# A change to a kernel

A Trainium2 kernel in Tile for eight cores. Each change is traced through the code before it is run; then its result is given, and at the end why.

## The reference

~~~python
import jax, jax.numpy as jnp
from jax import lax
import numpy as np
D_MODEL = 2048
BATCH = 1
SEQ = 256
DEPTH = 1
SCONV_DIM = D_MODEL // 2
CONV_K = 3
POOL_DIM = D_MODEL // 2
POOL_WINDOWS = (2, 4, 8, 16)
POOL_GROUPS = len(POOL_WINDOWS)
POOL_GROUP_DIM = POOL_DIM // POOL_GROUPS
ATT_HEADS = 8
HEAD_DIM = 128
ATT_DIM = ATT_HEADS * HEAD_DIM
MOBA_BLOCK = 256
MOBA_TOPK = 3
QUERY_CHUNK = 32
N_BRANCH = 3
IN_DIM = 3 * SCONV_DIM + POOL_DIM + 3 * ATT_DIM + N_BRANCH * D_MODEL
D_FF = 5632
RMS_EPS = 1e-6
kernel_name = 'hybrid_conv_pool_moba_macaron'
def rmsnorm(x, g):
    xf = x.astype(jnp.float32)
    y = xf * lax.rsqrt(jnp.mean(xf * xf, axis=-1, keepdims=True) + RMS_EPS)
    return (y * g.astype(jnp.float32)).astype(x.dtype)
def swiglu(h, w_in, w_out):
    a, b = jnp.split(h @ w_in, 2, axis=-1)
    return (jax.nn.silu(a) * b) @ w_out
def short_conv_mixer(a_b, a_c, a_x, conv_w):
    u = a_c * a_x
    s = u.shape[1]
    up = jnp.pad(u, ((0, 0), (CONV_K - 1, 0), (0, 0)))
    conv = sum(conv_w[j] * up[:, j:j + s] for j in range(CONV_K))
    return a_b * conv
def causal_pool_mixer(p, pool_w, pool_scale):
    b, s, _ = p.shape
    pf = p.astype(jnp.float32).reshape(b, s, POOL_GROUPS, POOL_GROUP_DIM)
    cs = jnp.cumsum(pf, axis=1)
    t1 = jnp.arange(1, s + 1, dtype=jnp.float32)
    outs = []
    for g, w in enumerate(POOL_WINDOWS):
        c = cs[:, :, g]
        prev = jnp.pad(c, ((0, 0), (w, 0), (0, 0)))[:, :s]
        mean = (c - prev) / jnp.minimum(t1, float(w))[None, :, None]
        outs.append(mean - pf[:, :, g])
    d = jnp.stack(outs, axis=2).astype(p.dtype)
    y = jnp.einsum('bsgc,gcd->bsgd', d, pool_w).reshape(b, s, POOL_DIM)
    return y * pool_scale
def moba_attention(q, k, v):
    b, s, _ = q.shape
    nb = -(-s // MOBA_BLOCK)
    sp = nb * MOBA_BLOCK
    n_sel = min(MOBA_TOPK, nb)
    def heads(z):
        return z.reshape(b, s, ATT_HEADS, HEAD_DIM).transpose(0, 2, 1, 3)
    qh = heads(q)
    pad = ((0, 0), (0, 0), (0, sp - s), (0, 0))
    kh = jnp.pad(heads(k), pad)
    vh = jnp.pad(heads(v), pad)
    kb = kh.reshape(b, ATT_HEADS, nb, MOBA_BLOCK, HEAD_DIM)
    vb = vh.reshape(b, ATT_HEADS, nb, MOBA_BLOCK, HEAD_DIM)
    kbar = jnp.mean(kb.astype(jnp.float32), axis=3)
    slopes = jnp.exp2(-(8.0 / ATT_HEADS) * jnp.arange(1, ATT_HEADS + 1, dtype=jnp.float32))
    scale = HEAD_DIM ** -0.5
    blk_ids = jnp.arange(nb)
    key_off = jnp.arange(MOBA_BLOCK)
    gather = jax.vmap(jax.vmap(lambda tab, idx: tab[idx]))
    def chunk(c):
        start = c * QUERY_CHUNK
        qc = lax.dynamic_slice_in_dim(qh, start, QUERY_CHUNK, axis=2)
        t = (start + jnp.arange(QUERY_CHUNK)).astype(jnp.float32)
        own = start // MOBA_BLOCK
        gate = jnp.einsum('bhqd,bhnd->bhqn', qc.astype(jnp.float32), kbar)
        gate = jnp.where(blk_ids < own, gate, -jnp.inf)
        _, sel = lax.top_k(gate, n_sel)
        valid = jnp.arange(n_sel) < own
        k_sel = gather(kb, sel)
        v_sel = gather(vb, sel)
        s_sel = jnp.einsum('bhqd,bhqjkd->bhqjk', qc, k_sel).astype(jnp.float32) * scale
        pos_sel = (sel[..., None] * MOBA_BLOCK + key_off).astype(jnp.float32)
        s_sel = s_sel - slopes[:, None, None, None] * (t[:, None, None] - pos_sel)
        s_sel = jnp.where(valid[:, None], s_sel, -jnp.inf)
        k_own = lax.dynamic_slice_in_dim(kh, own * MOBA_BLOCK, MOBA_BLOCK, axis=2)
        v_own = lax.dynamic_slice_in_dim(vh, own * MOBA_BLOCK, MOBA_BLOCK, axis=2)
        s_own = jnp.einsum('bhqd,bhkd->bhqk', qc, k_own).astype(jnp.float32) * scale
        dist = t[:, None] - (own * MOBA_BLOCK + key_off).astype(jnp.float32)[None, :]
        s_own = jnp.where(dist >= 0, s_own - slopes[:, None, None] * dist, -jnp.inf)
        scores = jnp.concatenate(
            [s_sel.reshape(b, ATT_HEADS, QUERY_CHUNK, n_sel * MOBA_BLOCK), s_own], axis=-1)
        pr = jax.nn.softmax(scores, axis=-1).astype(v.dtype)
        p_sel = pr[..., :n_sel * MOBA_BLOCK].reshape(b, ATT_HEADS, QUERY_CHUNK, n_sel, MOBA_BLOCK)
        p_own = pr[..., n_sel * MOBA_BLOCK:]
        return (jnp.einsum('bhqjk,bhqjkd->bhqd', p_sel, v_sel)
                + jnp.einsum('bhqk,bhkd->bhqd', p_own, v_own))
    out = lax.map(chunk, jnp.arange(s // QUERY_CHUNK))
    return out.transpose(1, 0, 3, 2, 4).reshape(b, s, ATT_DIM)
def hybrid_mixer(h, w_in, conv_w, conv_w_out, pool_w, pool_scale, pool_w_out, attn_w_out, w_out):
    b, s, _ = h.shape
    proj = h @ w_in
    splits = np.cumsum([SCONV_DIM, SCONV_DIM, SCONV_DIM, POOL_DIM, ATT_DIM, ATT_DIM, ATT_DIM]).tolist()
    a_b, a_c, a_x, p, q, k, v, g = jnp.split(proj, splits, axis=-1)
    y_a = short_conv_mixer(a_b, a_c, a_x, conv_w) @ conv_w_out
    y_b = causal_pool_mixer(p, pool_w, pool_scale) @ pool_w_out
    y_c = moba_attention(q, k, v) @ attn_w_out
    gates = jax.nn.sigmoid(g.astype(jnp.float32)).astype(h.dtype).reshape(b, s, N_BRANCH, D_MODEL)
    merged = gates[:, :, 0] * y_a + gates[:, :, 1] * y_b + gates[:, :, 2] * y_c
    return merged @ w_out
def setup_float32(seed: int = 0) -> dict:
    key = jax.random.key(0)
    ks = jax.random.split(key, 20)
    f32 = jnp.float32
    def w(k, shape, fan_in):
        return jax.random.normal(k, shape, f32) * (fan_in ** -0.5)
    def gain(k, shape, noise):
        return 1.0 + noise * jax.random.normal(k, shape, f32)
    L = DEPTH
    return {
        'x': jax.random.normal(ks[0], (BATCH, SEQ, D_MODEL), f32),
        'ffn1_norm': gain(ks[1], (L, D_MODEL), 0.05),
        'ffn1_w_in': w(ks[2], (L, D_MODEL, 2 * D_FF), D_MODEL),
        'ffn1_w_out': w(ks[3], (L, D_FF, D_MODEL), D_FF),
        'mix_norm': gain(ks[4], (L, D_MODEL), 0.05),
        'mix_w_in': w(ks[5], (L, D_MODEL, IN_DIM), D_MODEL),
        'conv_w': w(ks[6], (L, CONV_K, SCONV_DIM), CONV_K),
        'conv_w_out': w(ks[7], (L, SCONV_DIM, D_MODEL), SCONV_DIM),
        'pool_w': w(ks[8], (L, POOL_GROUPS, POOL_GROUP_DIM, POOL_GROUP_DIM), POOL_GROUP_DIM),
        'pool_scale': gain(ks[9], (L, POOL_DIM), 0.1),
        'pool_w_out': w(ks[10], (L, POOL_DIM, D_MODEL), POOL_DIM),
        'attn_w_out': w(ks[11], (L, ATT_DIM, D_MODEL), ATT_DIM),
        'mix_w_out': w(ks[12], (L, D_MODEL, D_MODEL), D_MODEL),
        'ffn2_norm': gain(ks[13], (L, D_MODEL), 0.05),
        'ffn2_w_in': w(ks[14], (L, D_MODEL, 2 * D_FF), D_MODEL),
        'ffn2_w_out': w(ks[15], (L, D_FF, D_MODEL), D_FF),
        'final_norm': gain(ks[16], (D_MODEL,), 0.05),
    }
def reference_float32(x, ffn1_norm, ffn1_w_in, ffn1_w_out, mix_norm, mix_w_in, conv_w, conv_w_out,
              pool_w, pool_scale, pool_w_out, attn_w_out, mix_w_out, ffn2_norm, ffn2_w_in,
              ffn2_w_out, final_norm):
    for l in range(DEPTH):
        x = x + 0.5 * swiglu(rmsnorm(x, ffn1_norm[l]), ffn1_w_in[l], ffn1_w_out[l])
        x = x + hybrid_mixer(rmsnorm(x, mix_norm[l]), mix_w_in[l], conv_w[l], conv_w_out[l],
                             pool_w[l], pool_scale[l], pool_w_out[l], attn_w_out[l], mix_w_out[l])
        x = x + 0.5 * swiglu(rmsnorm(x, ffn2_norm[l]), ffn2_w_in[l], ffn2_w_out[l])
    return rmsnorm(x, final_norm)
_drawn_inputs = setup_float32
def setup_float32(seed=0):
    import zlib
    import numpy as np
    out = dict(_drawn_inputs(seed))
    spreads = {}
    factors = {'ffn2_norm': 3.404}
    for name, (base, spread) in spreads.items():
        noise = np.random.default_rng([zlib.crc32(name.encode()), seed]).standard_normal(out[name].shape)
        drawn = base * np.exp(spread * noise) if base else spread * noise
        out[name] = __import__('jax').numpy.asarray(drawn.astype(out[name].dtype))
    for name, factor in factors.items():
        out[name] = (out[name] * factor).astype(out[name].dtype)
    return out
def setup_inputs():
    return {k: jnp.asarray(v).astype(jnp.bfloat16) for k, v in setup_float32(0).items()}
def reference(**inputs):
    out = reference_float32(**{k: v.astype(jnp.float32) for k, v in inputs.items()})
    return jax.tree.map(lambda v: v.astype(jnp.bfloat16), out)
~~~

## The kernel

This version passes the check below. Parts that the changes do not touch are left out, as marked.

~~~python
import numpy as np
import ml_dtypes
import concourse.bass as bass
from concourse import mybir
from concourse.masks import make_identity
BF = mybir.dt.bfloat16
F32 = mybir.dt.float32
I32 = mybir.dt.int32
ACT = mybir.ActivationFunctionType
ALU = mybir.AluOpType
AX = mybir.AxisListType
ALL8 = ("core_a", "core_b", "hbm")
GROUPS = [list(range(8))]
EPS = 1e-6
WINDOW = 2.5
WINDOW_FIRST = 3.0
WINDOW_LAST = 2.1
WINDOW_D2 = 2.3
def input_shard_spec():
    return {
        "ffn1_w_out": (None, ALL8, None),
        "ffn2_w_out": (None, None, ALL8),
# ... lines 23 to 58 left out
def _pos(k):
    return 8 * (k % 2) + k // 2
def _tile_at(pos):
    return 2 * (pos % 8) + pos // 8
def kernel(tc, ins, outs):
# ... lines 64 to 76 left out
    ):
        def bank(shape=(128, 512), dt=F32):
            return pp.tile(list(shape), dt, name="pb", tag="pb")
        xt = [wp.tile([128, 2048], BF, name="xtok%d" % h, tag=t) for h, t in enumerate(("w_attn_w_out", "w_g"))]
        vecs = cp.tile([128, 128], BF, name="vecs")
        vec0 = cp.tile([16, 128], BF, name="vec0")
        epst = cp.tile([128, 1], F32, name="epst")
        ones = cp.tile([128, 128], BF, name="ones")
        ident = cp.tile([128, 128], BF, name="ident")
# ... lines 86 to 89 left out
        for h in range(2):
            for j in range(2):
                (nc.sync, nc.scalar)[j].dma_start(out=xt[h][:, j * 1024:(j + 1) * 1024], in_=x[0, h * 128:(h + 1) * 128, j * 1024:(j + 1) * 1024])
        nc.sync.dma_start(out=vec0[:], in_=ins["ffn1_norm"][0, :].rearrange("(t p) -> t p", p=128))
        pid = nc.sync.partition_id()
        for i, n in enumerate(("mix_norm", "ffn2_norm")):
            nc.gpsimd.dma_start(out=vecs[16 * i:16 * i + 16, :], in_=ins[n][0, :].rearrange("(t p) -> t p", p=128))
        for g in range(2):
            nc.gpsimd.dma_start(out=vecs[64 + 3 * g:67 + 3 * g, :], in_=ins["conv_w"][0, :, 128 * g:128 * g + 128])
        nc.gpsimd.dma_start(out=vecs[70:71, :], in_=ins["pool_scale"][:, :])
        wq = []
        window = [WINDOW_FIRST]
        def wdma(out, in_, us):
            d = nc.sync.dma_start(out=out, in_=in_)
            flight = 0.0
            for p, c in reversed(wq):
                flight += c
                if flight > window[0]:
                    tc.add_manual_dep(d.ins, p.ins.name, mybir.DependencyInfo(mybir.DependencyClass.Sync, mybir.DependencyReason.DATA), reason="bounded prefetch")
                    break
            wq.append((d, us))
        def load_u(name, n):
            w = ins[name]
            wu = wp.tile([128, 16, 1408], BF, name="wu", tag="wu")
            def piece(k0, k1, c0, c1, s):
                wdma(wu[:, k0:k1, 704 * s + c0:704 * s + c1],
                     w[0, 128 * k0:128 * k1, bass.ds(pid * 704 + 5632 * s + c0, c1 - c0)].rearrange("(k p) c -> p k c", p=128),
                     (k1 - k0) * (c1 - c0) / 1290)
# ... lines 118 to 125 left out
        wd = wp.tile([128, 6, 2048], BF, name="wd", tag="wd")
        nc.vector.memset(wd[0:64, 5, :], 0.0)
        def load_d(name):
            w, d = ins[name], wd
            for j in range(4):
                c = slice(512 * j, 512 * j + 512)
                for k0, k1 in ((0, 2), (2, 4), (4, 5)):
                    wdma(d[:, k0:k1, c], w[0, 64 + 128 * k0:64 + 128 * k1, c].rearrange("(k p) c -> p k c", p=128), 0.4 * (k1 - k0))
                wdma(d[64:128, 5, c], w[0, 0:64, c], 0.2)
        wu = load_u("ffn1_w_in", 4)
        load_d("ffn1_w_out")
        window[0] = WINDOW
        xo = ap.tile([32, 2048], BF, name="xo", tag="send")
        wdma(xo[0:16, :], x[0, bass.ds(pid * 16, 16), :], 0.2)
        wdma(xo[16:32, :], x[0, bass.ds(pid * 16 + 128, 16), :], 0.2)
        bb = cp.tile([128, 768], BF, name="bb")
        wdma(bb[:], bb_d[bass.ds(pid, 1), :, :].rearrange("o p f -> (o p) f"), 0.6)
        inv = cp.tile([128, 262], F32, name="inv")
        wdma(inv[:], inv_d[bass.ds(pid, 1), :].to_broadcast([128, 262]), 0.4)
        mw = ins["mix_w_in"]
        def load_p(tile_ap, col, width):
            n = 8 if width == 128 else 4
            for k in range(0, 16, n):
                wdma(tile_ap[:, k:k + n, :], mw[0, 128 * k:128 * (k + n), bass.ds(col, width)].rearrange("(k p) c -> p k c", p=128), 1.46 if width == 128 else 0.8)
        w_r = [wp.tile([128, 16, 256], BF, name="w_r%d" % i) for i in range(3)]
        w_p = wp.tile([128, 16, 256], BF, name="w_p")
        pair = pid // 2
        role = pid % 2
        for i in range(3):
            load_p(w_r[i], role * 4096 + pair * 256 + 1024 * i, 256)
        load_p(w_p, pair * 256 + 3072, 256)
        w_pw = wp.tile([128, 2, 128], BF, name="w_pw")
        w_g, w_bo, w_mo = [], [], []
        def load_d2():
            t = wp.tile([128, 44, 256], BF, name="wd2", tag="wd")
            w = ins["ffn2_w_out"][0].rearrange("(r q) c -> q r c", q=704)
            def tail():
                for r in range(8):
                    wdma(t[16 * r:16 * r + 16, 40:44, :], ins["ffn2_w_out"][0, 704 * r:704 * r + 64, :].rearrange("(c p) f -> p c f", p=16), 0.1)
            for k in range(5):
                if k == 2:
                    tail()
                dst = t[:, 0:16, :].rearrange("p (r k) c -> p r k c", k=2)[:, :, k, :] if k < 2 else t[:, 16:40, :].rearrange("p (r k) c -> p r k c", k=3)[:, :, k - 2, :]
                for r in range(0, 8, 2):
                    wdma(dst[:, r:r + 2, :], w[64 + 128 * k:192 + 128 * k, r:r + 2, :], 0.4)
            return t
        def load_gates():
            g = wp.tile([128, 3, 16, 256], BF, name="wg", tag="w_g")
            for i in range(3):
                w_g.append(g[:, i])
                load_p(w_g[i], pid * 256 + 7168 + 2048 * i, 256)
            wdma(w_pw[:], ins["pool_w"][0, 0, :, :].rearrange("(k p) c -> p k c", p=128), 0.36)
            for n in ("conv_w_out", "pool_w_out", "attn_w_out"):
                t = wp.tile([128, 8, 256], BF, name="wo_" + n, tag="w_" + n)
                for k in range(0, 8, 4):
                    wdma(t[:, k:k + 4, :], ins[n][0, 128 * k:128 * k + 512, :].rearrange("(k p) c -> p k c", p=128), 0.8)
                w_bo.append(t)
        def load_mo():
            t = wp.tile([128, 2, 2048], BF, name="wmo", tag="w_mo")
            for k in range(2):
                for j in range(2):
                    c = slice(1024 * j, 1024 * j + 1024)
                    wdma(t[:, k, c], ins["mix_w_out"][0, 128 * k:128 * k + 128, c], 0.8)
            w_mo.append(t)
        actT = []
        for h in range(2):
            t = cp.tile([128, 6, 128], BF, name="act%d" % h)
            nc.vector.memset(t[0:64, 5, :], 0.0)
            actT.append(t)
        gv = cp.tile([128, 128], F32, name="gv")
        g0 = cp.tile([128, 16], F32, name="g0")
        G = [g0[:], gv[:, 0:16], gv[:, 16:32]]
        hx = [wp.tile([128, 16, 128], BF, name="hx%d" % h, tag=t) for h, t in enumerate(("w_conv_w_out", "w_pool_w_out"))]
        def load_gains():
            p = bank((128, 128), BF)
            nc.tensor.transpose(p[:], vecs[:], ident[:])
            nc.vector.tensor_copy(gv[:, 0:32].rearrange("p (i b a) -> p i b a", b=2, a=8), p[:, 0:32].rearrange("p (i a b) -> p i b a", b=2, a=8))
            nc.vector.tensor_copy(gv[:, 64:71], p[:, 64:71])
        warm = cp.tile([128, 1], F32, name="warm")
        def sqrt_table():
            nc.scalar.activation(warm[:], epst[:], ACT.Sqrt)
        def warm_up():
            sqrt_table()
            p = bank((128, 128))
            for i in range(50):
                nc.tensor.matmul(p[:], ones[:], ones[:], start=True, stop=True)
            p = bank((128, 16), BF)
            nc.tensor.transpose(p[:], vec0[:], ident[0:16, 0:16])
            return p
        def x_square(h):
            jk = hx[h][:].rearrange("p (j k) t -> p j (k t)", j=2)
            ssq = sp.tile([128, 3 - h], F32, name="ssq%d" % h)
            nc.scalar.activation(jk[:, 0, :], xt[h][:, 0:1024], ACT.Square, accum_out=ssq[:, 0:1])
            if h == 0:
                nc.scalar.activation(jk[:, 1, 640:1024], xt[h][:, 1664:2048], ACT.Square, accum_out=ssq[:, 2:3])
                nc.vector.scalar_tensor_tensor(out=jk[:, 1, 0:640], in0=xt[h][:, 1024:1664], scalar=1.0, in1=xt[h][:, 1024:1664], op0=ALU.mult, op1=ALU.mult, accum_out=ssq[:, 1:2])
            else:
                nc.scalar.activation(jk[:, 1, :], xt[h][:, 1024:2048], ACT.Square, accum_out=ssq[:, 1:2])
            return ssq
        def x_root(ssq):
            ms = sp.tile([128, 1], F32, name="ms")
            nc.vector.tensor_reduce(out=ms[:], in_=ssq[:], op=ALU.add, axis=AX.X)
            nc.scalar.activation(ms[:], ms[:], ACT.Sqrt, bias=epst[:], scale=1.0 / 2048)
            return ms
        def x_scale(h, ms):
            rs = sp.tile([128, 1], F32, name="rs")
            nc.vector.reciprocal(rs[:], ms[:])
            for j in range(2):
                c = slice(1024 * j, 1024 * j + 1024)
                nc.vector.tensor_scalar(out=xt[h][:, c], in0=xt[h][:, c], scalar1=rs[:], scalar2=None, op0=ALU.mult)
        def xpose(h, between=None):
            ht = hx[h]
            pts = [bank((128, 8, 128), BF) for j in range(2)]
            for kk in range(16):
                nc.tensor.transpose(pts[kk // 8][:, kk % 8, :], xt[h][:, kk * 128:kk * 128 + 128], ident[:])
            def evict(j, k0, k1):
                nc.vector.tensor_tensor(out=ht[:, 8 * j + k0:8 * j + k1, :], in0=pts[j][:, k0:k1, :], in1=G[0][:, 8 * j + k0:8 * j + k1].unsqueeze(2).to_broadcast([128, k1 - k0, 128]), op=ALU.mult)
            evict(0, 0, 4)
            if between is not None:
                ms = between()
            for k in range(5):
                nc.scalar.activation(ht[:, 8 + k, :], pts[1][:, k, :], ACT.Copy, scale=G[0][:, 8 + k:9 + k])
            evict(0, 4, 8)
            if between is not None:
                x_scale(1, ms)
            evict(1, 5, 8)
        res = [cp.tile([128, 16, 16], F32, name="res%d" % h) for h in range(2)]
        def load_res():
            po = bank((128, 16, 32), BF)
            for k in range(16):
                nc.tensor.transpose(po[:, _pos(k), :], xo[:, k * 128:k * 128 + 128], ident[0:32, 0:32])
            for h in range(2):
                nc.vector.tensor_copy(res[h][:], po[:, :, 16 * h:16 * h + 16])
        def hk_x(ht):
            return lambda k: ht[:, k, :]
        def hk_g(ht):
            return lambda k: ht[:, :, _pos(k), :]
        def mm_up(wu, ps, cols, hk, ks):
            for i, c in enumerate(cols):
                for k in ks:
                    nc.tensor.matmul(ps[:, i, :], wu[:, k, c:c + 128], hk(k), start=k == 0 and i == 0, stop=k == 15 and i == len(cols) - 1)
# ... lines 267 to 270 left out
        def glu0(h, sil, pa, pb, after=None):
            nc.scalar.activation(sil[0:64, 0:3, :], pa[64:128, 0:3, :], ACT.Silu)
            nc.scalar.activation(sil[64:128, 0:2, :], pa[0:64, 1:3, :], ACT.Silu)
            nc.scalar.activation(sil[64:128, 5, :], pa[0:64, 0, :], ACT.Silu)
            if after is not None:
                after()
            nc.vector.tensor_tensor(out=actT[h][:, 0:2, :], in0=sil[:, 0:2, :], in1=pb[:, 0:2, :], op=ALU.mult)
        def new_sil():
            return sp.tile([128, 6, 128], BF, name="sil", tag="sil")
        def up0(wu, hks, order, between=None, after=None):
# ... lines 281 to 292 left out
            return sils
        def up1(wu, hk, h, sil, mid=None, part=None, early=None):
            pa, k0 = part or (bank((128, 4, 128)), 0)
            if early is not None:
# ... lines 297 to 310 left out
        def down(w, nk, rhs, engs="bbbb", mid=None):
            snd = ap.tile([128, 8, 16, 16], BF, name="snd", tag="send")
            for n in range(4):
                if mid is not None and n in mid:
                    mid[n]()
                ps = bank((128, 4, 128))
                kg = ((0, 1, 5), (2, 3, 4)) if nk == 6 else (range(nk),)
                last = kg[-1][-1]
                for ks in kg:
                    for c in range(4):
                        ct = 4 * n + 2 * (c % 2) + c // 2
                        for k in ks:
                            nc.tensor.matmul(ps[:, c, :], w[:, k, ct * 128:ct * 128 + 128], rhs(k), start=k == 0 and c == 0, stop=k == last and c == 3)
                for b in range(2):
                    dst = snd[:, :, 8 * b + 2 * n:8 * b + 2 * n + 2, :].rearrange("p s c t -> p c s t")
                    src = ps[:, 2 * b:2 * b + 2, :].rearrange("p c (s t) -> p c s t", t=16)
                    if engs[n] == "a" or (engs[n] == "b" and b == 0):
                        nc.scalar.copy(dst, src)
                    else:
                        nc.vector.tensor_copy(dst, src)
            return snd
        def reduce_scatter(cc, snd, rcv):
            sem = cc.free.pop(0)
            n = cc.remote_dma_broadcast_einops(rcv[:], snd[:].rearrange("p s c t -> p s (c t)"), remote_sem=sem, rearrange="R p S f -> S p R f")
            cc.wait_inc(sem, n, acquire=[rcv[:]])
            return rcv
        def all_gather(cc, src, rcv):
            sem = cc.free.pop(0)
            n = cc.remote_dma_broadcast_einops(rcv[:], src, remote_sem=sem, repeat="R p f -> S p R f")
            cc.wait_inc(sem, n, acquire=[rcv[:]])
            return rcv
        def exchange(outs_, sems, stream):
            return tc.collective(replica_groups=GROUPS, shared_outs=[t[:] for t in outs_], sems=sems, stream=stream)
        def rsqrt(ps, w):
            v = sp.tile([128, w], F32, name="nv")
            nc.vector.tensor_scalar(out=v[:], in0=ps[:], scalar1=EPS, scalar2=None, op0=ALU.add)
            i = sp.tile([128, w], I32, name="ni")
            nc.vector.tensor_scalar(out=i[:], in0=v[:].bitcast(I32), scalar1=1, scalar2=None, op0=ALU.logical_shift_right)
            nc.vector.tensor_scalar(out=i[:], in0=i[:], scalar1=-1.0, scalar2=float(0x5F3759DF), op0=ALU.mult, op1=ALU.add)
            y = i[:].bitcast(F32)
            for n in range(2):
                t = sp.tile([128, w], F32, name="nt%d" % n)
                y2 = sp.tile([128, w], F32, name="ny%d" % n)
# ... lines 354 to 358 left out
        def fold1(rcv, h, scale, g):
            fold1a(rcv)
            return fold1b(rcv, h, scale, g)
        def fold1a(rcv):
            nc.vector.tensor_tensor(out=rcv[:, 0:4, :], in0=rcv[:, 0:4, :], in1=rcv[:, 4:8, :], op=ALU.add)
            nc.vector.tensor_tensor(out=rcv[:, 0:2, :], in0=rcv[:, 0:2, :], in1=rcv[:, 2:4, :], op=ALU.add)
        def fold1b(rcv, h, scale, g):
            r2 = res[h][:].rearrange("p c t -> p (c t)")
            for j in range(2):
                nc.vector.scalar_tensor_tensor(out=r2, in0=rcv[:, j, :], scalar=scale, in1=r2, op0=ALU.mult, op1=ALU.add)
            sq = sp.tile([128, 16, 16], BF, name="sq", bufs=1)
            nc.scalar.activation(sq[:], res[h][:], ACT.Square)
            gx = sp.tile([128, 16, 16], F32, name="gx", bufs=1)
            nc.vector.tensor_tensor(out=gx[:], in0=res[h][:], in1=g.unsqueeze(2).to_broadcast([128, 16, 16]), op=ALU.mult)
            return sq, gx
        def fold2(sqgx, fast=False):
            sq, gx = sqgx
            pq = bank((128, 16, 16))
            nc.tensor.matmul(pq[:], ones[:], sq[:], start=True, stop=True)
            ps = sp.tile([128, 16], F32, name="ssq16", bufs=1)
            nc.vector.tensor_reduce(out=ps[:], in_=pq[:].rearrange("p c t -> p t c"), op=ALU.add, axis=AX.X)
            if fast:
                rt = sp.tile([128, 16], F32, name="rt16")
                nc.scalar.activation(rt[:], ps[:], ACT.Sqrt, bias=epst[:])
                rstd = sp.tile([128, 16], F32, name="rr16")
                nc.vector.reciprocal(rstd[:], rt[:])
            else:
                rstd = rsqrt(ps, 16)
            hs = sp.tile([128, 16, 16], BF, name="hs", bufs=1)
            nc.vector.tensor_tensor(out=hs[:], in0=gx[:], in1=rstd[:].unsqueeze(1).to_broadcast([128, 16, 16]), op=ALU.mult)
            return hs
        def gather_h(cc, hs, ht):
            all_gather(cc, hs[:].rearrange("p c t -> p (c t)"), ht)
            return ht[:].rearrange("p r (c t) -> p r c t", t=16)
        bands = bb[:, 384:640]
        band_prev = bb[:, 640:768]
        kT = cp.tile([128, 2, 256], BF, name="kT")
        vt = cp.tile([128, 2, 2, 128], BF, name="vt")
        pt = cp.tile([128, 2, 256], BF, name="pt")
        ut = cp.tile([128, 2, 258], F32, name="ut")
        nc.vector.memset(ut[:, :, 0:2], 0.0)
        pscale = gv[:, 70:71]
        is_conv, is_att = inv[:, 260:261], inv[:, 261:262]
        def mm16(ps, w, c0, hk):
            for k in range(16):
                nc.tensor.matmul(ps, w[:, k, c0:c0 + 128], hk(k), start=k == 0, stop=k == 15)
        class Mix:
            def __init__(self, h, ht):
                self.h = h
                self.hk = hk_g(ht)
                self.tok = slice(128 * h, 128 * h + 128)
                self.br = sp.tile([128, 3, 128], BF, name="br", tag="brs")
                self.kw = 128 * (h + 1)
            def proj(self, w, mid=None):
                ps = bank((128, 2, 128))
                for c in range(2):
                    if c == 1 and mid is not None:
                        mid()
                    mm16(ps[:, c, :], w, 128 * c, self.hk)
                return ps
            def qk(self):
                self.p0 = self.proj(w_r[0])
                self.qT = sp.tile([128, 2, 128], BF, name="qT", bufs=1)
                nc.scalar.copy(self.qT[:], self.p0[:])
                self.p1 = self.proj(w_r[1])
                nc.scalar.copy(kT[:, :, self.tok], self.p1[:])
            def vx(self):
                self.p2 = self.proj(w_r[2])
                acs = sp.tile([128, 2, 128], F32, name="acs", tag="cv", bufs=1)
                nc.scalar.activation(acs[:], self.p1[:], ACT.Copy, scale=is_conv)
                self.vs = sp.tile([128, 2, 128], BF, name="vs", bufs=1)
                nc.scalar.activation(self.vs[:], self.p2[:], ACT.Copy, scale=is_att)
                o = 128 * self.h
                nc.vector.tensor_tensor(out=ut[:, :, o + 2:o + 130], in0=acs[:], in1=self.p2[:], op=ALU.mult)
            def pp(self, mid=None):
                ps = self.proj(w_p, mid)
                self.ps_ = sp.tile([128, 2, 128], BF, name="pps", bufs=1)
                nc.scalar.copy(self.ps_[:], ps[:])
            def scores(self):
                kw, h = self.kw, self.h
                pS = bank((128, 2, 256))
                for g in range(2):
                    nc.tensor.matmul(pS[:, g, 0:kw], self.qT[:, g, :], kT[:, g, 0:kw], start=True, stop=True)
                dist = bb[:, 0:128] if h == 0 else bb[:, 128:384]
                s = sp.tile([128, 2, 256], F32, name="sc", bufs=1)
                mx = sp.tile([128, 2], F32, name="mx")
                self.den = sp.tile([128, 2], F32, name="den")
                self.P = sp.tile([128, 2, 256], BF, name="P", bufs=1)
                for g in range(2):
                    nc.vector.scalar_tensor_tensor(out=s[:, g, 0:kw], in0=pS[:, g, 0:kw], scalar=inv[:, 256 + g:257 + g], in1=dist, op0=ALU.mult, op1=ALU.add)
                nc.vector.tensor_reduce(out=mx[:], in_=s[:, :, 0:kw], op=ALU.max, axis=AX.X, negate=True)
                nc.vector.tensor_tensor(out=mx[:], in0=mx[:], in1=inv[:, 258:260], op=ALU.mult)
                for g in range(2):
                    nc.scalar.activation(self.P[:, g, 0:kw], s[:, g, 0:kw], ACT.Exp, bias=mx[:, g:g + 1], scale=inv[:, 258 + g:259 + g], accum_out=self.den[:, g:g + 1])
            def softmax(self):
                kw = self.kw
                nc.vector.reciprocal(self.den[:], self.den[:])
                for g in range(2):
                    nc.vector.tensor_scalar(out=self.P[:, g, 0:kw], in0=self.P[:, g, 0:kw], scalar1=self.den[:, g:g + 1], scalar2=None, op0=ALU.mult)
            def vp_t(self):
                ps = bank((128, 4, 128), BF)
                for c in range(2):
                    nc.tensor.transpose(ps[:, c, :], self.vs[:, c, :], ident[:])
                for c in range(2):
                    nc.tensor.transpose(ps[:, 2 + c, :], self.ps_[:, c, :], ident[:])
                nc.scalar.copy(vt[:, self.h, :, :], ps[:, 0:2, :])
                nc.scalar.copy(pt[:, self.h, :], ps[:, 2:4, :].rearrange("p c t -> p (c t)"))
            def conv(self):
                o = 128 * self.h
                cv = sp.tile([128, 2, 128], F32, name="cv", bufs=1)
                for g in range(2):
                    cw = gv[:, 64 + 3 * g:67 + 3 * g]
                    nc.vector.tensor_scalar(out=cv[:, g, :], in0=ut[:, g, o:o + 128], scalar1=cw[:, 0:1], scalar2=None, op0=ALU.mult)
                    for t in (1, 2):
                        nc.vector.scalar_tensor_tensor(out=cv[:, g, :], in0=ut[:, g, o + t:o + t + 128], scalar=cw[:, t:t + 1], in1=cv[:, g, :], op0=ALU.mult, op1=ALU.add)
                nc.vector.tensor_tensor(out=cv[:], in0=cv[:], in1=self.p0[:], op=ALU.mult)
                self.cv = cv
            def p_t(self):
                h = self.h
                pT = bank((128, 2, 2, 128), BF)
                for g in range(2):
                    for j in range(h + 1):
                        nc.tensor.transpose(pT[:, g, j, :], self.P[:, g, 128 * j:128 * j + 128], ident[:])
                self.PT = sp.tile([128, 2, 2, 128], BF, name="PT", bufs=1)
                nc.vector.tensor_copy(self.PT[:, :, 0:h + 1, :], pT[:, :, 0:h + 1, :])
            def pool_band(self):
                h = self.h
                pD = bank((128, 2, 128))
                for c in range(2):
                    cs = slice(128 * c, 128 * c + 128)
                    nc.tensor.matmul(pD[:, c, :], pt[:, h, cs], bands[:, self.tok], start=True, stop=h == 0)
                    if h == 1:
                        nc.tensor.matmul(pD[:, c, :], pt[:, 0, cs], band_prev, start=False, stop=True)
                self.dT = sp.tile([128, 2, 128], BF, name="dT", tag="qT", bufs=1)
                nc.vector.tensor_tensor(out=self.dT[:], in0=pD[:], in1=inv[:, self.tok].unsqueeze(1).to_broadcast([128, 2, 128]), op=ALU.mult)
            def pv(self):
                h = self.h
                pO = bank((128, 2, 128))
                for g in range(2):
                    for j in range(h + 1):
                        nc.tensor.matmul(pO[:, g, :], vt[:, j, g, :], self.PT[:, g, j, :], start=j == 0, stop=j == h)
                nc.vector.tensor_tensor(out=self.br[:, 0:2, :], in0=self.cv[:], in1=pO[:], op=ALU.add)
            def pool_out(self):
                pY = bank((128, 128))
                for c in range(2):
                    nc.tensor.matmul(pY[:], w_pw[:, c, :], self.dT[:, c, :], start=c == 0, stop=c == 1)
                nc.scalar.activation(self.br[:, 2, :], pY[:], ACT.Copy, scale=pscale)
            def gather(self, cc, bra):
                all_gather(cc, self.br[:].rearrange("p b t -> p (b t)"), bra)
                self.bra = bra[:].rearrange("p r (b t) -> p r b t", t=128)
            def gate_init(self):
                self.gt = sp.tile([128, 3, 2, 128], BF, name="gt", tag="sil")
            def gate(self, i, mid=None):
                ps = bank((128, 2, 128))
                for c in range(2):
                    mm16(ps[:, c, :], w_g[i], c * 128, self.hk)
                    if c == 0 and mid is not None:
                        mid()
                nc.scalar.activation(self.gt[:, i, :, :], ps[:], ACT.Tanh, scale=0.5)
            def branch(self, i, split=False):
                banks = [bank((128, 2, 128)) for c in range(2 if split else 1)]
                if i == 0:
                    self.tmp = [sp.tile([128, 2, 128], F32, name="tmp%d" % j, bufs=1) for j in range(2)]
                    self.mg = sp.tile([128, 2, 128], BF, name="mg", bufs=1)
                dst = self.tmp[0] if i == 0 else self.tmp[1]
                o = self.tmp[0] if i == 1 else self.mg
                def combine(c, ps):
                    nc.vector.scalar_tensor_tensor(out=dst[:, c, :], in0=self.gt[:, i, c, :], scalar=1.0, in1=ps[:, c, :], op0=ALU.add, op1=ALU.mult)
                    if i > 0:
                        nc.vector.tensor_tensor(out=o[:, c, :], in0=self.tmp[0][:, c, :], in1=self.tmp[1][:, c, :], op=ALU.add)
                for c in range(2):
                    for k in range(8):
                        r, b = ((k // 2 * 2, k % 2), (k, 2), (k // 2 * 2 + 1, k % 2))[i]
                        nc.tensor.matmul(banks[c % len(banks)][:, c, :], w_bo[i][:, k, c * 128:c * 128 + 128], self.bra[:, r, b, :], start=k == 0, stop=k == 7)
                    if split:
                        combine(slice(c, c + 1), banks[c])
                if not split:
                    combine(slice(0, 2), banks[0])
            def out(self, engs="bbbb"):
                return down(w_mo[0], 2, lambda k: self.mg[:, k, :], engs)
            def out_k(self, engs="aava"):
                snd = ap.tile([128, 8, 16, 16], BF, name="snd", tag="send")
                pss = [bank((128, 4, 128)) for j in range(4)]
                for k in range(2):
                    for j in range(4):
                        for c in range(4):
                            ct = _tile_at(4 * j + c)
                            nc.tensor.matmul(pss[j][:, c, :], w_mo[0][:, k, ct * 128:ct * 128 + 128], self.mg[:, k, :], start=k == 0 and c == 0, stop=k == 1 and c == 3)
                        if k == 1:
                            dst = snd[:, :, 4 * j:4 * j + 4, :].rearrange("p s c t -> p c s t")
                            src = pss[j][:].rearrange("p c (s t) -> p c s t", t=16)
                            if engs[j] == "a":
                                nc.scalar.copy(dst, src)
                            else:
                                nc.vector.tensor_copy(dst, src)
                return snd
        def load_final():
            two = sp.tile([128, 128], F32, name="two", tag="sc", bufs=1)
            nc.sync.dma_start(out=two[:], in_=iq_d[:, :])
            gn = sp.tile([128, 256], BF, name="gn", tag="P", bufs=1)
            nc.sync.dma_start(out=gn[:], in_=ins["final_norm"][:].unsqueeze(0).to_broadcast([128, 256]))
            return two, gn
        def push(cc, dst, src, pattern="R p f -> S p R f", **kw):
            sem = cc.free.pop(0)
            n = cc.remote_dma_broadcast_einops(dst, src, remote_sem=sem, repeat=pattern, **kw)
            cc.wait_inc(sem, n, acquire=[dst])
        def share_res(cc, h, dst):
            sem = cc.free.pop(0)
            n = cc.remote_dma_broadcast_einops(dst, res[h][:], remote_sem=sem, rearrange="R p (b S) t -> S p b R t")
            cc.wait_inc(sem, n, acquire=[dst])
        def share_lo(cc, h, dst):
            push(cc, dst[:, 0:16, :].rearrange("p (r k) t -> p r k t", k=2), actT[h][:, 0:2, :], "R p k t -> S p R k t")
        def share_hi(cc, h, dst):
            push(cc, dst[:, 40:44, :], actT[h][64:128, 5, :], "R (c p) t -> S (R p) c t", sizes={"c": 4, "p": 16})
            push(cc, dst[:, 16:40, :].rearrange("p (r k) t -> p r k t", k=3), actT[h][:, 2:5, :], "R p k t -> S p R k t")
        def down_cols(cc, w, acts, resg, ot, ssg, two, gn, before=None):
            zg = sp.tile([128, 2, 128], BF, name="zg", tag="hs", bufs=1)
            jz = sp.tile([128, 128], BF, name="jz", tag="sq", bufs=1)
            ss = sp.tile([128, 2], F32, name="ssz")
            pss = [bank((128, 128)) for b in range(2)]
            for ks in (range(16), range(40, 44)):
                for b in range(2):
                    if ks[0] == 0:
                        nc.tensor.matmul(pss[b][:], resg[:, b].rearrange("p r t -> p (r t)"), two[:], start=True, stop=False)
                    for k in ks:
                        nc.tensor.matmul(pss[b][:], acts[:, k, :], w[:, k, 128 * b:128 * b + 128], start=False, stop=False)
            if before is not None:
                before()
            for b in range(2):
                for k in range(16, 40):
                    nc.tensor.matmul(pss[b][:], acts[:, k, :], w[:, k, 128 * b:128 * b + 128], start=False, stop=k == 39)
                nc.scalar.activation(jz[:], pss[b][:], ACT.Square, scale=0.5, accum_out=ss[:, b:b + 1])
                nc.vector.scalar_tensor_tensor(out=zg[:, b, :], in0=pss[b][:], scalar=0.5, in1=gn[:, 128 * b:128 * b + 128], op0=ALU.mult, op1=ALU.mult)
# ... lines 592 to 595 left out
        def finish_rows(h, ot, ssg):
            ms = sp.tile([128, 1], F32, name="ms")
            nc.vector.tensor_reduce(out=ms[:], in_=ssg.rearrange("p r b -> p (r b)"), op=ALU.add, axis=AX.X)
            rt = sp.tile([128, 1], F32, name="rt")
            nc.scalar.activation(rt[:], ms[:], ACT.Sqrt, bias=epst[:], scale=1.0 / 2048)
            rstd = sp.tile([128, 1], F32, name="rr")
# ... lines 602 to 610 left out
        with tc.manual_schedule(engines={eng.PE, eng.DVE, eng.Activation}):
            def act(h):
                return lambda k: actT[h][:, k, :]
            ONE = lambda h: [(h, 0, 16)]
            box = {}
            def early(key, fn):
                def run():
                    box[key] = fn()
                return run
            rcv1 = [ap.tile([128, 8, 256], BF, name="rcvA", tag="rcv", bufs=1), wp.tile([128, 8, 256], BF, name="rcvB", tag="w_mo")]
            hb1 = [ap.tile([128, 8, 256], BF, name="hg%d" % h, tag="h") for h in range(2)]
            bra = [ap.tile([128, 8, 384], BF, name="bra%d" % h, tag="br") for h in range(2)]
            with exchange([*rcv1, *hb1, bra[0]], 5, "first") as cc:
# ... lines 624 to 630 left out
                ssq1 = x_square(1)
                xpose(0, lambda: x_root(ssq1))
                order = [(0, 0, 4), (-1, 0, 0), (0, 4, 8), (1, 0, 4), (1, 4, 8), (0, 8, 12), (1, 8, 12), (0, 12, 16), (1, 12, 16)]
                sils = up0(wu, {0: fx[0], 1: fx[1]}, order, lambda: xpose(1))
                up1(wu, fx[0], 0, sils[0])
                pa1 = bank((128, 4, 128))
                def fill(k0):
                    return lambda: mm_up(wu, pa1, CA1, fx[1], range(k0, k0 + 4))
                ra = reduce_scatter(cc, down(wd, 6, act(0), mid={2: fill(0), 3: fill(4)}), rcv1[0])
                load_res()
                load_gains()
                up1(wu, fx[1], 1, sils[1], lambda: fold1a(ra), (pa1, 8))
                f = fold1b(ra, 0, 0.5, G[1])
                snd = down(wd, 6, act(1), "aaaa", {1: early("h", lambda: gather_h(cc, fold2(f, True), hb1[0]))})
                h0 = box["h"]
                rb = reduce_scatter(cc, snd, rcv1[1])
                load_gates()
                A = Mix(0, h0)
                A.qk()
                f = fold1(rb, 1, 0.5, G[1])
                load_mo()
                window[0] = WINDOW_LAST
                wu2 = load_u("ffn2_w_in", 2)
                A.vx()
                f1 = f
                A.pp(early("h", lambda: gather_h(cc, fold2(f1, True), hb1[1])))
                h1 = box["h"]
                A.scores()
                A.softmax()
                A.gate_init()
                A.gate(0)
                A.vp_t()
                def band_a():
                    A.p_t()
                    A.pool_band()
                A.gate(1, band_a)
                A.conv()
                A.pv()
                def br_out_a():
                    A.pool_out()
                    A.gather(cc, bra[0])
                A.gate(2, br_out_a)
                B = Mix(1, h1)
                B.qk()
                A.branch(0)
                B.scores()
                A.branch(1)
                B.softmax()
                A.branch(2)
                B.vx()
                B.p_t()
                B.pp()
                B.conv()
            late = [wp.tile([128, 2, 2048], BF, name="late%d" % i, tag=t) for i, t in enumerate(("w_r0", "w_r1", "w_r2", "w_p"))]
            rcvA2 = ap.tile([128, 8, 256], BF, name="rcvA2", tag="rcv", bufs=1)
            rcv2 = [rcvA2[:], late[0][:, 0, :].rearrange("p (r f) -> p r f", r=8)]
            hb2 = [late[i][:, 1, :].rearrange("p (r f) -> p r f", r=8) for i in range(2)]
            with tc.collective(replica_groups=GROUPS, shared_outs=[bra[1][:], *rcv2, *hb2], sems=5, stream="second") as cc:
                cc.free = list(cc.sems)
                ra = reduce_scatter(cc, A.out(), rcv2[0])
                B.vp_t()
                B.gate_init()
                def band():
                    B.pool_band()
                    B.pv()
                B.gate(0, band)
                B.pool_out()
                B.gather(cc, bra[1])
                B.gate(1)
                f = fold1(ra, 0, 0.5, G[2])
                B.gate(2, early("h", lambda: gather_h(cc, fold2(f), hb2[0])))
                h0 = box["h"]
                B.branch(0)
                B.branch(1)
                B.branch(2, True)
                two, gn = load_final()
                window[0] = WINDOW_D2
                wd2 = load_d2()
                hk = hk_g(h0)
                rb = reduce_scatter(cc, B.out_k(), rcv2[1])
                def fold_b():
                    sqrt_table()
                    box["f"] = fold1(rb, 1, 0.5, G[2])
                sils = up0(wu2, {0: hk}, ONE(0), None, fold_b)
                up1(wu2, hk, 0, sils[0], early=early("h", lambda: gather_h(cc, fold2(box["f"], True), hb2[1])))
                h1 = box["h"]
            actg = wp.tile([128, 2, 44, 128], BF, name="actg", tag="w_g")
            actg = [actg[:, h] for h in range(2)]
# ... lines 719 to 722 left out
            with tc.collective(replica_groups=GROUPS, shared_outs=[*actg, *resg, *ots, *ssg], sems=15, stream="third") as cc:
# ... lines 724 to 726 left out
                for h in range(2):
                    share_res(cc, h, resg[h])
                hk = hk_g(h1)
                sils = up0(wu2, {1: hk}, ONE(1))
                share_lo(cc, 1, actg[1])
                up1(wu2, hk, 1, sils[1])
                share_hi(cc, 1, actg[1])
                sqrt_table()
                down_cols(cc, wd2, actg[0], resg[0], ots[0], ssg[0], two, gn)
                down_cols(cc, wd2, actg[1], resg[1], ots[1], ssg[1], two, gn, lambda: finish_rows(0, ots[0], ssg[0]))
                finish_rows(1, ots[1], ssg[1])
~~~

## The check

Each version is built for the chip and then run in the instruction-level simulator with its race detector on. The run must end, and the outputs must be finite and agree with the reference within bounds. A version can fail by a data race, a semaphore race, a deadlock, NaN or inf, wrong values, a read of memory that it has not written, or a refusal by the build. The simulator fills memory that was never written with NaN and refuses most reads of bytes that still belong to an earlier tile. Tile gives a tile its slot at its first write; tiles of one tag take their slots in the order in which the code first writes them, while other ready work may be reordered; a deadlock over slots is found when the kernel is built.

## Change 1, to the kernel above

~~~diff
--- before.py
+++ after.py
@@ -173,8 +173,9 @@
             g = wp.tile([128, 3, 16, 256], BF, name="wg", tag="w_g")
             for i in range(3):
                 w_g.append(g[:, i])
+                if i == 2:
+                    wdma(w_pw[:], ins["pool_w"][0, 0, :, :].rearrange("(k p) c -> p k c", p=128), 0.36)
                 load_p(w_g[i], pid * 256 + 7168 + 2048 * i, 256)
-            wdma(w_pw[:], ins["pool_w"][0, 0, :, :].rearrange("(k p) c -> p k c", p=128), 0.36)
             for n in ("conv_w_out", "pool_w_out", "attn_w_out"):
                 t = wp.tile([128, 8, 256], BF, name="wo_" + n, tag="w_" + n)
                 for k in range(0, 8, 4):
@@ -416,10 +417,11 @@
                         mid()
                     mm16(ps[:, c, :], w, 128 * c, self.hk)
                 return ps
-            def qk(self):
-                self.p0 = self.proj(w_r[0])
+            def q(self, mid=None):
+                self.p0 = self.proj(w_r[0], mid)
                 self.qT = sp.tile([128, 2, 128], BF, name="qT", bufs=1)
                 nc.scalar.copy(self.qT[:], self.p0[:])
+            def k(self):
                 self.p1 = self.proj(w_r[1])
                 nc.scalar.copy(kT[:, :, self.tok], self.p1[:])
             def vx(self):
@@ -508,12 +510,15 @@
                 self.bra = bra[:].rearrange("p r (b t) -> p r b t", t=128)
             def gate_init(self):
                 self.gt = sp.tile([128, 3, 2, 128], BF, name="gt", tag="sil")
-            def gate(self, i, mid=None):
+            def gate(self, i, mid=None, at=(1, 0)):
                 ps = bank((128, 2, 128))
                 for c in range(2):
-                    mm16(ps[:, c, :], w_g[i], c * 128, self.hk)
-                    if c == 0 and mid is not None:
-                        mid()
+                    for k in range(16):
+                        if mid is not None and (c, k) == at:
+                            mid()
+                        nc.tensor.matmul(ps[:, c, :], w_g[i][:, k, c * 128:c * 128 + 128], self.hk(k), start=k == 0, stop=k == 15)
+                return ps
+            def gate_act(self, i, ps):
                 nc.scalar.activation(self.gt[:, i, :, :], ps[:], ACT.Tanh, scale=0.5)
             def branch(self, i, split=False):
                 banks = [bank((128, 2, 128)) for c in range(2 if split else 1)]
@@ -534,8 +539,8 @@
                         combine(slice(c, c + 1), banks[c])
                 if not split:
                     combine(slice(0, 2), banks[0])
-            def out(self, engs="bbbb"):
-                return down(w_mo[0], 2, lambda k: self.mg[:, k, :], engs)
+            def out(self, engs="bbbb", mid=None):
+                return down(w_mo[0], 2, lambda k: self.mg[:, k, :], engs, mid)
             def out_k(self, engs="aava"):
                 snd = ap.tile([128, 8, 16, 16], BF, name="snd", tag="send")
                 pss = [bank((128, 4, 128)) for j in range(4)]
@@ -646,7 +651,8 @@
                 rb = reduce_scatter(cc, snd, rcv1[1])
                 load_gates()
                 A = Mix(0, h0)
-                A.qk()
+                A.q()
+                A.k()
                 f = fold1(rb, 1, 0.5, G[1])
                 load_mo()
                 window[0] = WINDOW_LAST
@@ -658,47 +664,50 @@
                 A.scores()
                 A.softmax()
                 A.gate_init()
-                A.gate(0)
+                A.gate_act(0, A.gate(0))
                 A.vp_t()
-                def band_a():
+                A.conv()
+                A.softmax()
+                A.gate_act(1, A.gate(1))
+                A.pool_band()
+                B = Mix(1, h1)
+                def heads_a():
                     A.p_t()
-                    A.pool_band()
-                A.gate(1, band_a)
-                A.conv()
+                    A.pool_out()
+                B.q(heads_a)
                 A.pv()
-                def br_out_a():
-                    A.pool_out()
-                    A.gather(cc, bra[0])
-                A.gate(2, br_out_a)
-                B = Mix(1, h1)
-                B.qk()
+                A.gather(cc, bra[0])
+                B.k()
+                B.vx()
+                A.gate_act(2, A.gate(2))
+                B.scores()
+                B.conv()
                 A.branch(0)
-                B.scores()
                 A.branch(1)
                 B.softmax()
                 A.branch(2)
-                B.vx()
                 B.p_t()
                 B.pp()
-                B.conv()
             late = [wp.tile([128, 2, 2048], BF, name="late%d" % i, tag=t) for i, t in enumerate(("w_r0", "w_r1", "w_r2", "w_p"))]
             rcvA2 = ap.tile([128, 8, 256], BF, name="rcvA2", tag="rcv", bufs=1)
             rcv2 = [rcvA2[:], late[0][:, 0, :].rearrange("p (r f) -> p r f", r=8)]
             hb2 = [late[i][:, 1, :].rearrange("p (r f) -> p r f", r=8) for i in range(2)]
             with tc.collective(replica_groups=GROUPS, shared_outs=[bra[1][:], *rcv2, *hb2], sems=5, stream="second") as cc:
                 cc.free = list(cc.sems)
-                ra = reduce_scatter(cc, A.out(), rcv2[0])
-                B.vp_t()
+                ra = reduce_scatter(cc, A.out(mid={2: B.vp_t}), rcv2[0])
                 B.gate_init()
-                def band():
-                    B.pool_band()
-                    B.pv()
-                B.gate(0, band)
-                B.pool_out()
-                B.gather(cc, bra[1])
-                B.gate(1)
+                B.pool_band()
+                B.pv()
+                def pooled():
+                    B.pool_out()
+                    B.gather(cc, bra[1])
+                B.gate_act(0, B.gate(0, pooled))
+                g1 = B.gate(1)
+                sqrt_table()
                 f = fold1(ra, 0, 0.5, G[2])
-                B.gate(2, early("h", lambda: gather_h(cc, fold2(f), hb2[0])))
+                g2 = B.gate(2, early("h", lambda: gather_h(cc, fold2(f, True), hb2[0])), (0, 8))
+                B.gate_act(1, g1)
+                B.gate_act(2, g2)
                 h0 = box["h"]
                 B.branch(0)
                 B.branch(1)
~~~

### Trace

1. Hunks in order.
 - `load_gates`: the `w_pw` load is issued before the third `load_p` instead of after it (weight queue order).
 - `qk` splits into `q(mid)` and `k`; touches `p0`, tile `qT`, `p1`, `kT`.
 - `gate(i, mid, at)` returns its bank; `gate_act` does the Tanh into `gt`.
 - `out` gains `mid`, passed to `down`.
 - First collective: A and B calls are reordered. `A.conv()` and an `A.softmax()` appear after `A.vp_t()`; `A.pool_out` and `A.p_t` go inside `B.q`; `B.vx` and `B.conv` come earlier.
 - Second collective: `B.vp_t` goes inside `A.out`, `B.pool_out` and the gather inside gate 0, `fold2` becomes fast inside gate 2, and two Tanh calls are delayed. `sqrt_table()` is added.

2. `w_pw` order. Is it written before its first read? `load_gates()` runs before `A = Mix(0, h0)`, and `A.pool_out` comes much later. The DMA has the same destination, source and shape `[128, 2, 128]`. Its slot is its own tile. The window only adds edges back to earlier weight DMAs, so no cycle arises. This closes.

3. Tag `qT`, one slot, sequence `A.qT`, `A.dT`, `B.qT`, `B.dT`. `A.qT` is last read in `A.scores`. `A.dT` is written in `A.pool_band`. Is it read before `B.qT` takes the slot? In `B.q(heads_a)`, `proj` does c=0, then `mid()` runs `pool_out`, reading `self.dT`, then c=1, and only then `nc.scalar.copy(self.qT[:], self.p0[:])`. The read precedes. `B.qT` is read in `B.scores`, before `B.pool_band`. No slot cycle.

4. Tag `cv`, one slot, sequence `A.acs`, `A.cv`, `B.acs`, `B.cv`. `A.cv` is last read by `A.pv`, `in0=self.cv[:]`. `A.pv()` stands before `B.vx()`, so `B.acs` can be written. `B.acs` is read by the `ut` multiply in `B.vx`; `B.conv` follows. `A.conv` reads `ut` columns 0 to 129 and `B.vx` writes 130 to 257; `B.conv` reads 128 to 257. All are written before reading. `A.conv` also reads `self.p0`, which is finished long before.

5. Other single slots. `vs` and `pps`: `A.vp_t` precedes `B.vx` and `B.pp`. `P`: `A.p_t` is inside `B.q`, before `B.scores`. `PT`: `A.pv` precedes `B.p_t`. `B.vs` and `B.pps` stay until `B.vp_t` inside `A.out`, with no later writer between. `B.cv` is read by `B.pv` after that. These close.

6. PSUM. Can the bank allocation stall? The pool size is left out; eight banks exist. Counting from `B.p0` as 0: pT 1, pY 2, pO 3, p1 4, p2 5, gate 2 is 6, pS 7, and the first branch bank is 8. It may need `B.p0`, whose last reader is `B.conv`, and `B.conv()` stands before `A.branch(0)`. In the second collective g1, g2 and pq are open together, and the Tanh readers come right after; g1 is evicted before any branch bank. No stall is seen.

7. Accumulation in `gate`. `at=(0, 8)` runs `fold2` after k=0..7 of c=0. Does the inner matmul with `start=True` disturb the open group? `pq` is a separate bank tile, and the Trainium skill (PSUM page) limits the clear to the bank containing the output. For c=1, k=0 the start clears bits of the same bank, but c=0 has ended at k=15 and keeps its data. Products and flags equal those of `mm16`.

8. Names. `A.q`, `A.k`, `gate_act` and `out(mid=...)` are all defined; local `k` inside methods does not collide with method `k`. `down` tests `n in mid` with key 2, so `B.vp_t` runs once. The lambda `mid` in gate 2 sets `box["h"]` before `h0 = box["h"]`.

9. Semaphores and gathers. First collective pops rcvA, hg0, rcvB, hg1, bra0: five of five. Second: rcvA2, bra1, hb2[0], rcv2[1], hb2[1]: five of five. `A.gather` follows `pool_out` (writes `br[:, 2]`) and `pv` (writes `br[:, 0:2]`). `B.gather` follows `B.pv` and `B.pool_out` likewise. Within each collective no semaphore is shared.

10. `fold2(f, True)`: Sqrt of the sum plus eps, then reciprocal; the same path already serves other folds. `epst` is a written operand there as well. `sqrt_table` is a harmless Sqrt into `warm`. No value change is expected.

11. Softmax calls. How many for A? The hunk keeps as context `A.scores()`, `A.softmax()`, `A.gate_init()`, and adds `A.conv()`, `A.softmax()` after `A.vp_t()`. So A runs it twice, with no `scores` in between. `softmax` is in place: `nc.vector.reciprocal(self.den[:], self.den[:])`, then `P = P * den`.
 First trip with den = 10: den becomes 0.1, P becomes P/10. Second trip: den becomes 1/0.1 = 10, P becomes P/10*10 = P. Normalisation is undone.

12. Does anything restore it? `A.p_t` transposes `self.P` after the second call, and `A.pv` multiplies it with `vt` and adds to `cv` without dividing by den. Nothing later reads den. On cores with `is_conv`, `vs` is presumably scaled by zero via `is_att`, so they are unaffected; attention cores are not.

13. Size. P holds exp(score - max), so the largest entry is about 1 and den is at least 1. For slopes from 1/2 to 1/256 and up to 128 keys, den ranges from a few to tens. The attention part of tokens 0 to 127 is too large by that factor, and `attn_w_out`, the gate, `mix_w_out` and the residual carry it. The final norm cannot remove it, since the direction changes. Values stay finite: P is at most 1, so sums stay under about 128 times V. Tokens 128 to 255 are right, since B's softmax runs once.

14. Ordering of the two calls: both run on the vector engine with tracked tiles, so this is no race, and den stays positive, so no inf.

15. Weighing. The reordering closes on slots, banks and semaphores. The double softmax is certain on every schedule and leaves half the tokens with unnormalised attention. The forecast is finite but wrong outputs.

Verdict before the run: it gives wrong values (chance of passing: 3 in 100).

### Result

The version gave wrong values.

~~~text
AssertionError: relative error 4.722382e-01 > 2e-2
assert 0.47223818614442653 < 0.02
~~~

## Trying a fix

Step 11 found it: the second `A.softmax()` restores `den` and cancels the division, which gives the relative error 0.472 against the bound 0.02. Exactly one call must remain. The earlier one goes, so the change keeps its new place after `A.conv()`, still before `A.p_t()`.

~~~diff
--- before.py
+++ after.py
@@ -663,5 +663,4 @@
                 h1 = box["h"]
                 A.scores()
-                A.softmax()
                 A.gate_init()
                 A.gate_act(0, A.gate(0))
~~~

A's `P` is now divided by `den` once, before `A.p_t()` transposes it inside `B.q`. Between `A.scores()` and the remaining call nothing reads or rewrites `P` or `den`, and `A.conv()` needs neither, so the vector queue has no cycle. B still normalises once. The remaining risk is a second wrong value hidden under the large error, such as in the regrouped gates or the fast fold; steps 7 and 10 find none. Chance of passing: 94 in 100.

The patched version passed the check.

The pass confirms that one `A.softmax()` per `A.scores()` brings the outputs within the bound; the patched version was not run on a chip. The patch cures the fault and keeps every line that the change added. What it gives up is the early place of the call, right after `A.scores()`. Deleting the added call after `A.conv()` would also leave one normalisation, but no run tested it.

## Why change 1 failed

The rule comes from the code: `softmax` works in place on both `den` and `P` and is not idempotent, so it may run once for each `scores`. Before the change `A.softmax()` stood once, right after `A.scores()`.

On a chip. It would execute the same two reciprocals and four multiplies (one per head in each call), so its output would be wrong too (not run).

The trace in hindsight. Step 11 decided it: the two calls, the in-place reciprocal, and den going 10, 0.1, 10. Steps 12 and 13 carried it to the output, and the run bears out finite but wrong values; it does not show the size of the factor. Step 13's range for den, "from a few to tens", leaves out the first tokens: by the reference token 0 sees one key, so its den is 1 and the second call does it no harm. Step 6's count of banks holds too.

Step 6 rested on the left-out pool size. Step 12's `is_att` claim, marked "presumably", rested on left-out tables. The failing run got as far as comparing values, and the patched version passed, which settles the doubts over slots and banks for these builds; step 9's semaphore count also met no objection.

To carry over. When a reordering adds a call to an in-place method such as `softmax`, check that the old call was removed, and count how often each object's method runs between producer and consumer.
